# A change to a kernel

A Trainium2 kernel in raw Bass. Each change is traced through the code before it is run; then its result is given, and at the end why.

## The inputs

From the reference program:

~~~python
D_MODEL = 1024
BATCH = 1
SEQ = 1024
DEPTH = 1
DEC_BATCH = 1
DEC_SEQ = 512
PAST_LEN = 128
D_MIX = D_MODEL
HEAD_DIM = 64
CONV_W = 3 * D_MIX // 8
FOURIER_W = D_MIX // 4
SGU_W = D_MIX - CONV_W - FOURIER_W
CONV_HEADS = CONV_W // HEAD_DIM
FOURIER_GROUPS = FOURIER_W // HEAD_DIM
SGU_HEADS = SGU_W // HEAD_DIM
CONV_K = 3
CHUNK = 128
IN_W = 3 * CONV_W + FOURIER_W + 2 * SGU_W
SPLITS = (CONV_W, 2 * CONV_W, 3 * CONV_W, 3 * CONV_W + FOURIER_W, 3 * CONV_W + FOURIER_W + SGU_W)
N_EXPERTS = 16
CAPACITY_FACTOR = 2
D_EXPERT = D_MODEL
N_MOD = 6
EPS = 1e-6
kernel_name = 'hybrid_parallel_conv_fourier_sgu_ec_moe_encoder'
_drawn_inputs = setup_inputs
def setup_inputs(seed: int = 0) -> dict:
    key = jax.random.key(seed)
    ks = jax.random.split(key, 24)
    nrm = jax.random.normal
    f32 = jnp.float32
    return {
        'x_prompt': nrm(ks[0], (BATCH, SEQ, D_MODEL), f32),
        'x_sample': nrm(ks[1], (DEC_BATCH, DEC_SEQ, D_MODEL), f32),
        'c_prompt': nrm(ks[2], (BATCH, D_MODEL), f32),
        'c_sample': nrm(ks[3], (DEC_BATCH, D_MODEL), f32),
        'w_ada': nrm(ks[4], (DEPTH, D_MODEL, N_MOD * D_MODEL), f32) * (0.5 * D_MODEL ** -0.5),
        'b_ada': nrm(ks[5], (DEPTH, N_MOD * D_MODEL), f32) * 0.02,
        'g_mix': 1.0 + 0.02 * nrm(ks[6], (DEPTH, D_MODEL), f32),
        'w_in': nrm(ks[7], (DEPTH, D_MODEL, IN_W), f32) * D_MODEL ** -0.5,
        'conv_w': nrm(ks[8], (DEPTH, CONV_K, CONV_W), f32) * CONV_K ** -0.5,
        'g_sgu': 1.0 + 0.02 * nrm(ks[9], (DEPTH, SGU_W), f32),
        'w_spatial': nrm(ks[10], (DEPTH, SGU_HEADS, CHUNK, CHUNK), f32) * CHUNK ** -0.5,
        'b_spatial': 1.0 + 0.02 * nrm(ks[11], (DEPTH, SGU_HEADS, CHUNK), f32),
        'g_grp': 1.0 + 0.02 * nrm(ks[12], (DEPTH, D_MIX), f32),
        'w_out': nrm(ks[13], (DEPTH, D_MIX, D_MODEL), f32) * D_MIX ** -0.5,
        'g_ffn': 1.0 + 0.02 * nrm(ks[14], (DEPTH, D_MODEL), f32),
        'w_router': nrm(ks[15], (DEPTH, D_MODEL, N_EXPERTS), f32) * D_MODEL ** -0.5,
        'w_gate': nrm(ks[16], (DEPTH, N_EXPERTS, D_MODEL, D_EXPERT), f32) * D_MODEL ** -0.5,
        'w_up': nrm(ks[17], (DEPTH, N_EXPERTS, D_MODEL, D_EXPERT), f32) * D_MODEL ** -0.5,
        'w_down': nrm(ks[18], (DEPTH, N_EXPERTS, D_EXPERT, D_MODEL), f32) * D_EXPERT ** -0.5,
        'g_final': 1.0 + 0.02 * nrm(ks[19], (D_MODEL,), f32),
    }
def setup_inputs(seed=0):
    import zlib
    import numpy as np
    out = dict(_drawn_inputs(seed))
    spreads = {}
    factors = {'g_mix': 5.952,
     'g_sgu': 8.0,
     'b_spatial': 8.0,
     'g_grp': 8.0,
     'g_ffn': 8.0,
     'g_final': 2.829}
    for name, (base, spread) in spreads.items():
        noise = np.random.default_rng([zlib.crc32(name.encode()), seed]).standard_normal(out[name].shape)
        drawn = base * np.exp(spread * noise) if base else spread * noise
        out[name] = __import__('jax').numpy.asarray(drawn.astype(out[name].dtype))
    for name, factor in factors.items():
        out[name] = (out[name] * factor).astype(out[name].dtype)
    return out
~~~

## The kernel

This version passes the check below. Parts that the changes do not touch are left out, as marked.

~~~python
import numpy as np
import concourse.bass as bass
from concourse import mybir
P = 128
D = 1024
KB = D // P
W = (1024, 512)
BASE = (0, W[0])
TOK = sum(W)
NT = TOK // P
GT = 4
GW = GT * P
NG = tuple(w // GW for w in W)
# ... lines 14 to 16 left out
HD = 64
N_SGU = SGU_W // HD
COL = {"zb": 0, "zc": CONV_W, "za": 2 * CONV_W, "zf": 3 * CONV_W, "zu": 3 * CONV_W + FOUR_W,
       "zv": 3 * CONV_W + FOUR_W + SGU_W}
EPS = 1e-6
NE = 16
CAP_P, CAP_S = 2 * W[0] // NE, 2 * W[1] // NE
# ... lines 24 to 29 stand in the diff
RAW = 4
SPL = 6
FB = D // P
F32, F32R, U32 = mybir.dt.float32, mybir.dt.float32r, mybir.dt.uint32
ACT = mybir.ActivationFunctionType
ALU = mybir.AluOpType
# ... lines 36 to 42 stand in the diff
            ("ab", 0), ("zu", 1), ("zu", 2)]
    if s:
        return out
    mixed = []
# ... lines 47 to 59 stand in the diff
                out += [("ada", i, q) for q in range(4)]
            elif kind in COL:
                out.append(("wi", s, kind, i))
        if s == 0:
            out += [("wo", b) for b in range(KB - 1)] + [("dft", 0, 0), ("dft", 0, 1), ("wo", KB - 1)]
            out += [("dft", 0, m) for m in range(2, TL[0])]
        else:
            out += [("dft", 1, m) for m in range(TL[1])]
# ... lines 68 to 74 stand in the diff
        r = []
# ... lines 76 to 82 stand in the diff
                jobs.append((("ada", i), "dve"))
            elif kind == "ab":
                jobs += [(("ab", s, t), "act" if t % 2 else "dve") for t in range(TL[s])]
            else:
                jobs += [((kind, s, i, g), who[kind]) for g in range(NG[s])]
        if s:
            jobs.append((("idx", 0), "dve"))
        jobs += [(("sv", s, i, g), "dve") for i in range(3) for g in range(NG[s])]
        jobs += [(("even", s, fb), "act") for fb in range(2)] + [(("odd", s, fb), "dve") for fb in range(2)]
        for t in range(TL[s]):
            jobs += [(("out", s, t, k, h), "act" if k == 0 else "dve") for k in range(3) for h in range(2)]
# ... lines 94 to 117 left out
def encoder_kernel(nc, a, y_p, y_s):
    K = 1024
    base = (nc.sbuf_base + 63) // 64 * 64
    def at(name, offset, shape, dt=F32):
        return nc.alloc_sbuf_tensor_at(name, [P] + shape, dt, offset=base + int(offset))
    def pair(name, offsets, shape, dt=F32):
        return [at(f"{name}{s}", offsets[s] * K, shape(W[s]), dt) for s in range(2)]
    hT = pair("hT", (0, 0), lambda w: [2, KB, w], F32R)
    Yhl = pair("Yhl", (0, 0), lambda w: [KB, 2, w], F32R)
    Y = pair("Y", (64, 64), lambda w: [KB, w])
    wring = pair("wring", (96, 40), lambda w: [RS, 2, D], F32R)
    silw = at("silw", 120 * K, [KB, P], F32R)
    stage = at("stage", 124 * K, [2, GW])
    wo = at("wo", 96 * K, [KB, 2, D], F32R)
    xg = pair("xg", (128, 32), lambda w: [w // GW, GT, D])
    ht_a = pair("ht_a", (160, 64), lambda w: [2, GW])
    ht_d = pair("ht_d", (164, 68), lambda w: [2, GW])
    xjunk = pair("xjunk", (168, 80), lambda w: [D])
    zc_sb = pair("zc_sb", (128, 80), lambda w: [w])
    a_pad = pair("a_pad", (132, 82), lambda w: [w + 2])
    cv = pair("cv", (137, 85), lambda w: [w])
# ... lines 139 to 145 stand in the diff
    sqt = [pair("sqt0", (180, 174), lambda w: [w]), pair("sqt1", (160, 160), lambda w: [w])]
    wraw = at("wraw", 184 * K, [RS, D])
    svt = at("svt", 196 * K, [GW])
    e_sb = at("e_sb", 196 * K, [GW])
    ada_lo = at("ada_lo", 196 * K, [GW])
    rows = at("rows", 196 * K, [P])
    gtm_b = at("gtm_b", 164 * K, [D])
    shf_b = at("shf_b", 168 * K, [D])
    gsf_b = at("gsf_b", 172 * K, [D])
    gffn_b = at("gffn_b", 176 * K, [D])
    h2T = at("h2T", 176 * K, [4, GW])
# ... lines 157 to 160 left out
    L = at("L", 162 * K, [GT, 2, 32])
# ... lines 162 to 182 left out
    fin = at("fin", 32 * K, [NT, D])
    fjunk = at("fjunk", 80 * K, [D])
    top = [198 * K]
    def small(name, shape, dt=F32):
        t = at(name, top[0], shape, dt)
        n = 4
        for x in shape:
            n *= x
        top[0] += (n + 31) // 32 * 32
        return t
    ident = small("ident_sb", [P])
# ... lines 194 to 200 stand in the diff
    rsx = small("rsx", [NT])
    ssv = small("ssv", [NT])
    ssy = small("ssy", [NT, 3])
    rsy = small("rsy", [NT, 3])
    ss2 = small("ss2", [NT])
    rs2 = small("rs2", [NT])
    ssf = small("ssf", [NT])
    rsf = small("rsf", [NT])
    wrt = small("wrt", [KB, NE])
    chs = small("chs", [2, P])
    wspT = small("wspT", [N_SGU, P])
# ... lines 212 to 217 left out
    smax = small("smax", [TL[0]])
    tick = small("tick", [2])
    assert base + top[0] <= nc.sbuf_usable_end, (base + top[0], nc.sbuf_usable_end)
    ps = nc.alloc_psum_tensor("ps", [P, 8, GW], F32)
    mod_d = nc.dram_tensor("mod_d", [2, 6 * D], F32).ap()
    h2_d = nc.dram_tensor("h2_d", [TOK, D], F32).ap()
    acc_d = nc.dram_tensor("acc_d", [TOK, D], F32).ap()
    sem = nc.alloc_semaphore
    def sems(*names):
        return [sem(n) for n in names]
    jobs = bank_jobs()
# ... lines 229 to 239 stand in the diff
        eng.wait_ge(drained[drainer[key]], nth[key])
    def bank(*key):
        return ps[:, index[key] % 8, :]
    stream = weight_stream()
    raw_n = {c: n for n, c in enumerate(stream)}
    split_n = {c: n for n, c in enumerate(c for c in stream if c[0] != "dft")}
    ring = [c for c in stream if c[0] in ("ada", "wi")]
    ring_n = {c: n for n, c in enumerate(ring)}
    first_s = min(n for n, c in enumerate(ring) if c[:2] == ("wi", 1))
    ada_parts = {c: n for n, c in enumerate(c for c in ring if c[0] == "ada" and c[2] < 3)}
    dft_n = {c: n for n, c in enumerate(c for c in stream if c[0] == "dft" and (c[2] + 1) % (TL[c[1]] // 2))}
    ws_in = [sem(f"ws_in{i}") for i in range(RS)]
    ws_hi, ws_lo, ada_part_used, dft_used = sems("ws_hi", "ws_lo", "ada_part_used", "dft_used")
# ... lines 253 to 255 left out
    def wait_used(eng, c):
        if c in ada_parts:
            eng.wait_ge(ada_part_used, ada_parts[c] + 1)
        elif c[0] == "ada":
            wait_filled(eng, "ada", c[1])
        else:
            wait_filled(eng, c[2], c[1], c[3], NG[c[1]] - 1)
    def wait_h2t_slot(eng, s, g, b):
        n = T0[s] // GT + g
        if b >= 4:
            eng.wait_ge(lg_used, (KB - 1) * n + b - 3)
        elif n:
# ... lines 268 to 276 stand in the diff
    gfin_in, fin_in, fin_out = sem("gfin_in"), [sem(f"fin_in{i}") for i in range(NT)], sem("fin_out")
    xe_in, scattered = sems("xe_in", "scattered")
    sp_tick, pool_tick = sems("sp_tick", "pool_tick")
    dve_step, act_step = sems("dve_step", "act_step")
    ones_set, silw_zero, silc_ready, silw_hi, silw_ready = sems(
        "ones_set", "silw_zero", "silc_ready", "silw_hi", "silw_ready")
    ssx_ready, var_x, std_x, xn_ready = sems("ssx_ready", "var_x", "std_x", "xn_ready")
    gsm_ready, ht_mod, hT_hi, hT_lo, ada_lo_ready = sems(
        "gsm_ready", "ht_mod", "hT_hi", "hT_lo", "ada_lo_ready")
    var_v, std_v, v_ready, pads_set = sems("var_v", "std_v", "v_ready", "pads_set")
    y_hi, y_lo, sq_done, sq_added, var_y, std_y, rsy_ready = sems(
        "y_hi", "y_lo", "sq_done", "sq_added", "var_y", "std_y", "rsy_ready")
    gsf_ready, x2_ready, ss2_ready, var_2, std_2, h2_ready = sems(
        "gsf_ready", "x2_ready", "ss2_ready", "var_2", "std_2", "h2_ready")
    lg_used, lgt_zero, exp_in, exp_out, aff_ready, topk_ready, routed = sems(
        "lg_used", "lgt_zero", "exp_in", "exp_out", "aff_ready", "topk_ready", "routed")
    w_hi, w_split = sems("w_hi", "w_split")
    t_filled, t_hi, t_lo = sems("t_filled", "t_hi", "t_lo")
    gu_filled, lo_copied, gu_summed = sems("gu_filled", "lo_copied", "gu_summed")
    silu_done, hid_done, hid_hi, hid_lo = sems("silu_done", "hid_done", "hid_hi", "hid_lo")
    d_used, ysl_copied, ye_sum, ye_ready, ye_free = sems("d_used", "ysl_copied", "ye_sum", "ye_ready", "ye_free")
    gate_cur, idx_cur = sems("gate_cur", "idx_cur")
    ssf_ready, var_f, std_f, rsf_ready, fin_ready = sems("ssf_ready", "var_f", "std_f", "rsf_ready", "fin_ready")
# ... lines 300 to 307 left out
    w_in, w_ada, w_out = a["w_in"][0], a["w_ada"][0], a["w_out"][0]
# ... lines 309 to 311 left out
    def load_chunk(eng, e, j):
        slot = raw[:, j % RAW, :]
        if j < 8:
            src = (w_g, w_u)[j % 2][e, :, :, CW * (j // 2):CW * (j // 2 + 1)]
            dst = slot.rearrange("p (k f) -> p k f", k=KB)
        else:
            src = w_d[e, :, 2 * (j - 8):2 * (j - 8) + 2, :]
            dst = slot.rearrange("p (k f) -> p k f", k=2)
        eng.dma_start(dst, src).then_inc(raw_in[j % RAW], 16)
    with nc.Block() as block:
        @block.sync
        def _(sp):
            for name, at_row, n in (("c_prompt", V_C, 8), ("c_sample", V_C + 8, 8), ("g_mix", V_GMIX, 8),
                                    ("g_grp", V_GGRP, 8), ("g_sgu", V_GSGU, 3)):
                sp.dma_start(rows[at_row:at_row + n, :], a[name].rearrange("a (b n) -> (a b) n", n=P)
                             ).then_inc(rows_in, 16)
            sp.dma_start(rows[V_CONV:V_CONV + 9, :], a["conv_w"].rearrange("a k (b n) -> (a k b) n", n=P)
                         ).then_inc(rows_in, 16)
            def load_stream(n):
                c = stream[n]
                if n >= RS:
                    before = stream[n - RS]
                    if before in dft_n:
                        sp.wait_ge(dft_used, dft_n[before] + 1)
                    elif before[0] == "dft":
                        wait_filled(sp, ("even", "odd")[2 * before[2] // TL[before[1]]], before[1], 1)
                    else:
                        sp.wait_ge(ws_lo, split_n[before] + 1)
                slot = wraw[:, n % RS, :]
                if c[0] == "ada":
                    _, j, q = c
                    src = w_ada[2 * P * q:2 * P * (q + 1), GW * j:GW * (j + 1)].rearrange("(k p) n -> p k n", p=P)
                    slot = slot.rearrange("p (k n) -> p k n", k=2)
                elif c[0] == "wi":
                    col = COL[c[2]] + P * c[3]
                    src = w_in[:, col:col + P].rearrange("(k p) n -> p k n", p=P)
                    slot = slot.rearrange("p (k n) -> p k n", k=KB)
                elif c[0] == "wo":
                    src = w_out[P * c[1]:P * (c[1] + 1), :]
                else:
                    src = a[f"dft_{c[1]}"][c[2]].rearrange("p a n -> p (a n)")
                    slot = slot[:, 0:W[c[1]]]
                sp.dma_start(slot, src).then_inc(ws_in[n % RS], 16)
            def load_x(s, g):
                sp.dma_start(xg[s][:, g, :, :], x_of[s][GW * g:GW * (g + 1), :].rearrange("(t p) d -> p t d", p=P)
                             ).then_inc(x_in[2 * s + g], 16)
            def load_xr(tt):
                sp.dma_start(xr[:, tt % 2, :], x_rows(tt)).then_inc(xr_in[tt % 2], 16)
            n_next = [0]
            def stream_until(c):
                stop = len(stream) if c is None else raw_n[c]
# ... lines 363 to 373 stand in the diff
                sp.wait_ge(y_lo, KB * (s + 1))
                load_xr(T0[s])
                load_xr(T0[s] + 1)
                for col, dst, arrived in ((2 * D, gtm_b, gtm_in), (3 * D, shf_b, ffn_in), (4 * D, gsf_b, ffn_in)):
                    sp.dma_start(dst[:, :], mod_d[s:s + 1, col:col + D].to_broadcast([P, D])).then_inc(arrived, 16)
                sp.dma_start(gffn_b[:, :], a["g_ffn"].to_broadcast([P, D])).then_inc(ffn_in, 16)
                if s == 0:
                    for n in range(RS):
                        load_stream(n_next[0])
                        n_next[0] += 1
                else:
                    for s2 in range(2):
                        sp.dma_start(gtf_b[:, s2, :], mod_d[s2:s2 + 1, 5 * D:6 * D].to_broadcast([P, D])
                                     ).then_inc(gtf_in, 16)
                    for j in range(RAW):
                        load_chunk(sp, 0, j)
                for t in range(TL[s]):
                    tt = T0[s] + t
                    sp.wait_ge(h2_ready, tt + 1)
                    sp.dma_start(acc_d[P * tt:P * (tt + 1), :], x2[:, tt % 2, :]).then_inc(x2_out[tt % 2], 16)
                    sp.dma_start(h2_d[P * tt:P * (tt + 1), :], h2[:, tt % GT, :]).then_inc(h2_out[tt % GT], 16)
                    if t + 2 < TL[s]:
                        load_xr(tt + 2)
                if s == 0:
                    wait_filled(sp, "out", 0, TL[0] - 1, 2, 1)
                    load_x(1, 0)
            with sp.Fori(0, NE - 1) as e:
                for j in range(N_CH):
                    sp.wait_ge(w_split, e * N_CH + (j + 1))
                    sp.sem_inc(sp_tick, 1)
# ... lines 404 to 407 left out
            for j in range(N_CH - RAW):
                sp.wait_ge(w_split, (NE - 1) * N_CH + j + 1)
                load_chunk(sp, NE - 1, j + RAW)
            sp.dma_start(gfin_b[:, :], a["g_final"].rearrange("(a n) -> a n", a=1).to_broadcast([P, D])
                         ).then_inc(gfin_in, 16)
            sp.wait_ge(ye_free, NE + 1)
            for tt in range(NT):
                sp.dma_start(fin[:, tt, :], acc_d[P * tt:P * (tt + 1), :]).then_inc(fin_in[tt], 16)
            for tt in range(NT):
                sp.wait_ge(fin_ready, tt + 1)
                sp.dma_start(out_rows(tt), fin[:, tt, :]).then_inc(fin_out, 16)
            sp.wait_ge(fin_out, 16 * NT)
        @block.gpsimd
# ... lines 421 to 442 stand in the diff
                pool.wait_ge(idx_cur, copies)
                pool.sem_inc(pool_tick, 1)
                pool.indirect_dma_start(xe[:, 0, :], None, h2_d, bass.IndirectOffsetOnAxis(ap=icur[:, 0:1], axis=0)
                                        ).then_inc(xe_in, 16)
# ... lines 447 to 449 left out
            def scatter(e, copies):
# ... lines 451 to 455 left out
                pool.indirect_dma_start(acc_d, bass.IndirectOffsetOnAxis(ap=iscat[:, 0:1], axis=0), ye[:, 0, :],
                                        None, compute_op=ALU.add).then_inc(scattered, 16)
                pool.indirect_dma_start(acc_d, bass.IndirectOffsetOnAxis(ap=iscat[0:CAP_S, 1:2], axis=0),
                                        ye[0:CAP_S, 1, :], None, compute_op=ALU.add).then_inc(scattered, 16)
# ... lines 460 to 474 left out
        def _(act):
            n_step, n_split = [0], [0]
            def step(ins):
                ins.then_inc(act_step, 1)
                n_step[0] += 1
            def after_step():
                act.wait_ge(act_step, n_step[0])
            def drain(ins, *key):
                assert drainer[key] == "act"
                ins.then_inc(drained["act"], 1)
            def split_hi(c):
                n = raw_n[c]
                act.wait_ge(ws_in[n % RS], 16 * (n // RS + 1))
                if c[0] == "wo":
                    dst = wo[:, c[1], 0, :]
                    if c[1] == 3:
                        act.wait_ge(mod_out, 16 * N_ADA)
                    if c[1] == KB - 1:
                        wait_filled(act, "sv", 0, 2, NG[0] - 1)
                else:
                    dst = slot_of(c)[:, 0, :]
                    if ring_n[c] >= RS:
                        wait_used(act, ring[ring_n[c] - RS])
                act.activation(dst, wraw[:, n % RS, :], ACT.Copy).then_inc(ws_hi, 1)
            def split_ahead(chunks):
                last = ring_n[chunks[-1]] + 2
                end = len(ring) if ring_n[chunks[0]] >= first_s else first_s
                while n_split[0] <= min(last, end - 1):
                    split_hi(ring[n_split[0]])
                    n_split[0] += 1
            act.dma_start(ident[:, :], a["ident"]).then_inc(small_in, 16)
            act.dma_start(chs[:, :, :], a["dft_head"]).then_inc(small_in, 16)
            act.dma_start(wrt[:, :, :], a["w_router"][0].rearrange("(k p) n -> p k n", p=P)).then_inc(small_in, 16)
            act.dma_start(wsp6[:, :, :], a["w_spatial"][0].rearrange("h p q -> p h q")).then_inc(wsp_in, 16)
            wait_drained(act, "vec")
            act.activation(silc[:, :], VT[:, V_C:V_C + 16], ACT.Silu).then_inc(silc_ready, 1)
            act.wait_ge(silc_ready, 1)
            act.wait_ge(silw_zero, 1)
# ... lines 513 to 520 stand in the diff
                act.wait_ge(x_in[2 * s + g], 16)
                if s:
                    for i in range(GT):
                        act.wait_ge(h2_out[i], 16 * TL[0] // GT)
                for t in range(tt, tt + GT):
                    if t:
                        act.wait_ge(ssx_ready, t)
                    act.activation(xjunk[s][:, :], xg[s][:, g, t % GT, :], ACT.Square,
                                   accum_out=ssx[:, t:t + 1]).then_inc(ssx_ready, 1)
                act.wait_ge(var_x, tt // GT + 1)
                act.activation(rsx[:, tt:tt + GT], rsx[:, tt:tt + GT], ACT.Sqrt).then_inc(std_x, 1)
            def hT_drains(s, g):
                act.wait_ge(gsm_ready, 2)
                cols = slice(GW * g, GW * (g + 1))
                n_even = (s * NG[0] + g) * KB // 2
                for b in range(KB):
                    i = n_even + b // 2
                    if b % 2:
                        act.wait_ge(ht_mod, i + 1)
                        act.activation(hT[s][:, 0, b, cols], ht_d[s][:, (b // 2) % 2, :], ACT.Copy).then_inc(hT_hi, 1)
                    else:
                        wait_filled(act, "hT", s, g, b)
# ... lines 543 to 548 left out
                        drain(act.activation(hT[s][:, 0, b, cols], tmp, ACT.Copy), "hT", s, g, b)
            def mixers(s):
                for kind, i in z_steps(s):
# ... lines 552 to 554 left out
                    if kind == "ada":
                        ada_drain(i)
                    for g in range(NG[s]):
                        cols = slice(GW * g, GW * (g + 1))
                        if kind == "zc":
# ... lines 560 to 562 left out
                            drain(act.activation(zc_sb[s][:, cols], bank("zc", s, i, g), ACT.Copy), "zc", s, i, g)
# ... lines 564 to 592 left out
            def mixers_end(s):
# ... lines 594 to 607 left out
                for fb in range(2):
# ... lines 609 to 611 left out
                    drain(act.activation(e_sb[:, 0:half], bank("even", s, fb)[:, 0:half], ACT.Copy), "even", s, fb)
# ... lines 613 to 624 left out
            def router_drains(s, g):
                for b in range(0, KB, 2):
                    wait_filled(act, "h2T", s, g, b)
                    wait_h2t_slot(act, s, g, b)
                    drain(act.activation(h2T[:, b % 4, :], bank("h2T", s, g, b), ACT.Copy), "h2T", s, g, b)
# ... lines 630 to 632 left out
                drain(act.activation(lgT[32 * g:32 * g + NE, :], bank("lg", s, g)[0:NE, :], ACT.Copy), "lg", s, g)
            def residual(s):
                for t in range(TL[s]):
                    tt = T0[s] + t
                    for h in range(2):
# ... lines 638 to 640 left out
                        drain(act.activation(x2[:, tt % 2, GW * h:GW * (h + 1)], bank("out", s, t, 0, h), ACT.Copy,
# ... lines 642 to 649 left out
                    act.wait_ge(var_2, tt + 1)
                    act.activation(rs2[:, tt:tt + 1], rs2[:, tt:tt + 1], ACT.Sqrt).then_inc(std_2, 1)
                router_drains(s, NG[s] - 1)
            def softmax_exp(s):
# ... lines 654 to 664 stand in the diff
            mixers_end(0)
            residual(0)
            softmax_exp(0)
            x_stats(1, 0)
# ... lines 669 to 726 left out
        def _(pe):
            order = [0]
            def open_bank(*key):
                n = index[key]
                assert n == order[0], (key, n, order[0])
                order[0] += 1
                if n >= 8:
                    wait_drained(pe, *jobs[n - 8][0])
                return ps[:, n % 8, :]
            def fill(ins):
# ... lines 737 to 742 stand in the diff
                    c = ("ada", j, q)
                    pe.wait_ge(ws_lo, split_n[c] + 1)
                    for k in range(2):
                        for part in range(2):
                            ins = mm(out, silw[:, 2 * q + k, :], slot_of(c)[:, part, GW * k:GW * (k + 1)],
                                     q == k == part == 0, q == 3 and k == part == 1)
                    fill(ins) if q == 3 else ins.then_inc(ada_part_used, 1)
            def x_blocks(s):
# ... lines 751 to 756 stand in the diff
                        fill(tr)
            def w_in_block(s, kind, i):
                c = ("wi", s, kind, i)
                out = [open_bank(kind, s, i, g) for g in range(NG[s])]
                pe.wait_ge(ws_lo, split_n[c] + 1)
                for k in range(KB):
                    cols = slice(P * k, P * (k + 1))
                    for w, h in ((0, 0), (0, 1), (1, 0)):
                        for g in range(NG[s]):
                            last = k == KB - 1 and w == 1
                            ins = mm(out[g], slot_of(c)[:, w, cols], hT[s][:, h, k, GW * g:GW * (g + 1)],
# ... lines 768 to 770 left out
            def mixers(s):
                for b in (KB - 2, KB - 1):
                    wait_drained(pe, "hT", s, NG[s] - 1, b)
                pe.wait_ge(hT_lo, (T0[s] + TL[s]) // GT * KB // 2)
                for kind, i in z_steps(s):
# ... lines 776 to 779 left out
                    elif kind == "vt":
                        for g in range(NG[s]):
                            wait_drained(pe, "zv", s, i, g)
                            out = open_bank("vt", s, i, g)
                            for t in range(GT):
                                tr = pe.transpose(out[:, P * t:P * (t + 1)],
                                                  vF[s][:, (NG[s] * i + g) % 2, P * t:P * (t + 1)], ident[:, :])
                            fill(tr)
                    else:
                        wait_drained(pe, "zf", s, 1, NG[s] - 1)
                        for t in range(TL[s]):
# ... lines 791 to 793 left out
                            for fb in range(2):
                                ins = pe.matmul(out[:, 2 * P * fb:2 * P * (fb + 1)],
# ... lines 796 to 798 left out
            def gating(s):
                pe.wait_ge(v_ready, T0[s] + TL[s])
                wait_drained(pe, "wsp", 1)
                for i in range(3):
                    for g in range(NG[s]):
                        out = open_bank("sv", s, i, g)
                        for t in range(GT):
                            for q in range(2):
                                h = 2 * i + q
                                ins = pe.matmul(out[HD * q:HD * (q + 1), P * t:P * (t + 1)],
# ... lines 809 to 811 left out
            def sequence_dft(s):
# ... lines 813 to 815 left out
                for par, name in enumerate(("even", "odd")):
                    out = [open_bank(name, s, fb) for fb in range(2)]
                    for m in range(tiles * par, tiles * (par + 1)):
# ... lines 819 to 821 left out
                        for fb in range(2):
                            for ab in range(2):
                                ins = mm(out[fb][:, 0:half], AB[s][:, m, fb, ab, :],
# ... lines 825 to 830 left out
            def w_out_tile(s, t):
                tile = slice(P * t, P * (t + 1))
                for k, blocks in enumerate((range(0, 3), range(3, 5), range(5, 8))):
                    out = [open_bank("out", s, t, k, h) for h in range(2)]
                    if t == 0:
                        pe.wait_ge(y_lo, KB * s + (3, 8, 6)[k])
                        if s == 0:
                            pe.wait_ge(ws_lo, split_n["wo", blocks[-1]] + 1)
                    for b in blocks:
                        for y, w in ((0, 0), (0, 1), (1, 0)):
                            for h in range(2):
                                last = b == blocks[-1] and y == 1
                                ins = mm(out[h], Yhl[s][:, b, y, tile], wo[:, b, w, GW * h:GW * (h + 1)],
# ... lines 844 to 846 left out
            def router(s, g):
                pe.wait_ge(h2_ready, T0[s] + GT * (g + 1))
                lg = ps[:, index["lg", s, g] % 8, :]
                for b in range(KB + 2):
                    if b < KB:
                        out = open_bank("h2T", s, g, b)
                        for t in range(GT):
                            tr = pe.transpose(out[:, P * t:P * (t + 1)], h2[:, t, P * b:P * (b + 1)], ident[:, :])
                        fill(tr)
                    if b >= 2:
                        wait_drained(pe, "h2T", s, g, b - 2)
                        if b == 2:
                            wait_drained(pe, *jobs[index["lg", s, g] - 8][0])
                        ins = pe.matmul(lg[0:NE, :], wrt[:, b - 2, :], h2T[:, (b - 2) % 4, :], start=b == 2,
                                        stop=b == KB + 1)
                        if b < KB + 1:
                            ins.then_inc(lg_used, 1)
                assert order[0] == index["lg", s, g]
                order[0] += 1
                fill(ins)
            def index_columns(s):
                pe.wait_ge(topk_ready, s + 1)
                out = open_bank("idx", s)
                cap = CAPS[s]
                pe.transpose(out[0:cap, 0:NE], vals[0:NE, 0:cap], ident[0:NE, 0:NE])
                fill(pe.transpose(out[0:cap, NE:2 * NE], idxf[0:NE, 0:cap], ident[0:NE, 0:NE]))
            pe.wait_ge(rows_in, 16 * 6)
# ... lines 874 to 886 stand in the diff
                for i, h in enumerate(heads):
                    tr = pe.transpose(out[:, P * i:P * (i + 1)], wsp6[:, h, :], ident[:, :])
                fill(tr)
            for s in range(2):
# ... lines 891 to 895 left out
                for t in range(TL[s]):
                    w_out_tile(s, t)
                    if t == 0:
# ... lines 899 to 901 left out
                        for n in range(3 * TL[s]):
                            ins = pe.matmul(out[:, n:n + 1], SQ[s][:, n % 3, P * (n // 3):P * (n // 3 + 1)], ones[:, :],
# ... lines 904 to 908 left out
                wait_drained(pe, "lg", s, NG[s] - 1)
                out = open_bank("lt", s)
                for t in range(GT):
                    tr = pe.transpose(out[:, 64 * t:64 * (t + 1)], lgT[0:64, P * t:P * (t + 1)], ident[0:64, 0:64])
# ... lines 913 to 916 left out
                for g in range(NG[s]):
                    out = open_bank("aff", s, g)
                    for t in range(GT):
                        tr = pe.transpose(out[0:NE, P * t:P * (t + 1)], affm[:, GT * g + t, :], ident[:, :])
                    fill(tr)
            index_columns(1)
            def tokens(e):
                pe.wait_ge(xe_in, e * 32 + 32)
                for k in range(4):
                    for i in range(2):
                        cols = slice(P * (2 * k + i), P * (2 * k + i + 1))
                        pe.transpose(ps[:, k, CAP * i:CAP * i + CAP_P], xe[:, 0, cols], ident[:, :])
                        tr = pe.transpose(ps[:, k, CAP * i + CAP_P:CAP * (i + 1)], xe[0:CAP_S, 1, cols],
# ... lines 930 to 988 left out
        def _(dve):
            n_step, n_split = [0], [0]
            def step(ins):
                ins.then_inc(dve_step, 1)
                n_step[0] += 1
            def after_step():
                dve.wait_ge(dve_step, n_step[0])
            def drain(ins, *key):
                ins.then_inc(drained[drainer[key]], 1)
# ... lines 998 to 1002 left out
            def split_ahead(chunks):
                last = ring_n[chunks[-1]] + 2
                end = len(ring) if ring_n[chunks[0]] >= first_s else first_s
                while n_split[0] <= min(last, end - 1):
                    split_lo(ring[n_split[0]])
                    n_split[0] += 1
            wait_filled(dve, "vec")
            drain(dve.tensor_copy(VT[:, :], bank("vec")[:, 0:V_N]), "vec")
            dve.wait_ge(silw_hi, 1)
            dve.tensor_tensor(silw[:, :, 64:66], silc[:, :].rearrange("p (s k) -> p k s", s=2),
                              silw[:, :, 0:2].bitcast(F32), ALU.subtract).then_inc(silw_ready, 1)
# ... lines 1014 to 1025 stand in the diff
                dve.wait_ge(ssx_ready, tt + GT)
                r = rsx[:, tt:tt + GT]
                dve.tensor_scalar(r, ssx[:, tt:tt + GT], 1.0 / D, EPS, ALU.mult, ALU.add).then_inc(var_x, 1)
                dve.wait_ge(std_x, tt // GT + 1)
                step(dve.reciprocal(r, r))
                after_step()
                for t in range(GT):
                    x = xg[s][:, g, t, :]
                    dve.tensor_scalar(x, x, rsx[:, tt + t:tt + t + 1], None, ALU.mult).then_inc(xn_ready, 1)
            def hT_drains(s, g):
                cols = slice(GW * g, GW * (g + 1))
                n = (T0[s] // GT + g) * KB // 2
                for i in range(KB // 2):
                    b = 2 * i + 1
                    tmp = ht_d[s][:, i % 2, :]
                    wait_filled(dve, "hT", s, g, b)
                    dve.tensor_scalar(tmp, bank("hT", s, g, b), gsm[:, s, b:b + 1], modT[:, s, b:b + 1],
                                      ALU.mult, ALU.add).then_inc(ht_mod, 1)
                    wait_drained(dve, "hT", s, g, b - 1)
                    dve.tensor_tensor(hT[s][:, 1, b - 1, cols], ht_a[s][:, i % 2, :],
                                      hT[s][:, 0, b - 1, cols].bitcast(F32), ALU.subtract).then_inc(hT_lo, 1)
                    dve.wait_ge(hT_hi, n + i + 1)
                    drain(dve.tensor_tensor(hT[s][:, 1, b, cols], tmp, hT[s][:, 0, b, cols].bitcast(F32),
# ... lines 1049 to 1057 left out
            def ab_and_v(s):
                r = ssv[:, T0[s]:T0[s] + TL[s]]
                wait_drained(dve, "vt", s, 2, NG[s] - 1)
# ... lines 1061 to 1066 left out
                dve.tensor_scalar(r, r, 1.0 / SGU_W, EPS, ALU.mult, ALU.add).then_inc(var_v, 1)
# ... lines 1068 to 1076 left out
            def mixers(s, between):
# ... lines 1078 to 1080 left out
                for kind, i in z_steps(s):
# ... lines 1082 to 1086 left out
                    for g in range(NG[s]):
                        cols = slice(GW * g, GW * (g + 1))
# ... lines 1089 to 1108 left out
            def gating(s):
                dve.wait_ge(bsp_in, 16 * N_SGU)
                for i in range(3):
                    for g in range(NG[s]):
                        cols = slice(GW * g, GW * (g + 1))
# ... lines 1114 to 1216 left out
            def softmax(s):
# ... lines 1218 to 1225 left out
                for i in range(n * GT):
                    t, g = i // n, i % n
                    ins = dve.tensor_scalar(L2[:, t, g, :], L[:, t, g, 0:NE], smax[:, i:i + 1], None, ALU.subtract)
                    step(ins) if i < n * GT - 1 else ins.then_inc(exp_in, 1)
# ... lines 1230 to 1235 left out
                for i in range(n * GT):
                    t, g = i // n, i % n
                    ins = dve.tensor_scalar(affm[:, GT * g + t, :], L2[:, t, g, :], smax[:, i:i + 1], None, ALU.mult)
                    step(ins) if i < n * GT - 1 else ins.then_inc(aff_ready, 1)
            def aff_drains(s):
                for g in range(NG[s]):
                    wait_filled(dve, "aff", s, g)
                    drain(dve.tensor_copy(aff[0:NE, GW * g:GW * (g + 1)], bank("aff", s, g)[0:NE, :]), "aff", s, g)
                wait_drained(dve, "aff", s, NG[s] - 1)
# ... lines 1245 to 1254 left out
            def chosen(s):
                cap = CAPS[s]
                wait_filled(dve, "idx", s)
                if s:
                    step(dve.memset(gates[cap:P, s, :], 0.0))
                    step(dve.memset(rowid[cap:P, s, :], 0))
                    after_step()
                dve.tensor_copy(gates[0:cap, s, :], bank("idx", s)[0:cap, 0:NE]).then_inc(routed, 1)
                dve.tensor_scalar(rowid[0:cap, s, :], bank("idx", s)[0:cap, NE:2 * NE], float(BASE[s]), None, ALU.add
                                  ).then_inc(routed, 1)
# ... lines 1265 to 1282 stand in the diff
                wait_filled(dve, "wsp", n)
                drain(dve.tensor_copy(wspT[:, h0:h1, :].rearrange("p a n -> p (a n)"),
                                      bank("wsp", n)[:, 0:P * (h1 - h0)]), "wsp", n)
            mixers(0, lambda: None)
# ... lines 1287 to 1289 left out
            x_norm(1, 0)
# ... lines 1291 to 1323 left out
            def outputs(e):
# ... lines 1325 to 1329 left out
                for n in range(2):
                    cols = slice(GW * n, GW * (n + 1))
# ... lines 1332 to 1393 left out
~~~

## The check

Each version is built for the chip and then run in the instruction-level simulator with its race detector on. The run must end, and the outputs must be finite and agree with the reference within bounds. A version can fail by a data race, a semaphore race, a deadlock, NaN or inf, wrong values, a read of memory that it has not written, or a refusal by the build. The simulator fills memory that was never written with NaN and refuses most reads of bytes that still belong to an earlier tile.

## Change 1, to the kernel above

~~~diff
--- before.py
+++ after.py
@@ -24,6 +24,7 @@
 CAP = CAP_P + CAP_S
 CAPS = (CAP_P, CAP_S)
 N_ADA = 6 * D // GW
+N_MIX = 2 * D // GW
 RS = 3
 CW = 256
 N_CH = 12
@@ -36,7 +37,7 @@
 AX = mybir.AxisListType
 V_C, V_GMIX, V_GGRP, V_CONV, V_GSGU, V_N = 0, 16, 24, 32, 41, 44
 def z_steps(s):
-    out, blocks, ada = [], 0, 4
+    out, blocks, ada = [], 0, N_MIX
     for i in range(3):
         out += [("zc", i), ("za", i), ("zb", i)]
     out += [("zv", 0), ("zv", 1), ("vt", 0), ("zv", 2), ("vt", 1), ("zf", 0), ("vt", 2), ("zf", 1), ("zu", 0),
@@ -47,13 +48,13 @@
     for n, step in enumerate(out):
         mixed.append(step)
         blocks += step[0] in COL
-        if 2 * (ada - 3) <= blocks and out[min(n + 1, len(out) - 1)][0] != "vt":
+        if 2 * (ada - N_MIX + 1) <= blocks and out[min(n + 1, len(out) - 1)][0] != "vt":
             mixed.append(("ada", ada))
             ada += 1
     assert ada == N_ADA
     return mixed
 def weight_stream():
-    out = [("ada", j, i) for j in range(4) for i in range(4)]
+    out = []
     for s in range(2):
         for kind, i in z_steps(s):
             if kind == "ada":
@@ -68,7 +69,9 @@
     return out
 def bank_jobs():
     who = {"zc": "act", "za": "dve", "zb": "dve", "zf": "act", "zu": "act", "zv": "act", "vt": "dve"}
-    jobs = [(("vec",), "dve")] + [(("ada", j), "dve") for j in range(4)] + [(("mod",), "dve")]
+    jobs = [(("vec",), "dve")]
+    for j in range(N_MIX):
+        jobs += [(("ada", j), "dve")] + ([(("mod", j - 1), "dve_mod")] if j else [])
     def x_blocks(s):
         return [(("hT", s, g, b), "act" if b % 2 == 0 else "dve") for g in range(NG[s]) for b in range(KB)]
     def router(s, g):
@@ -76,7 +79,9 @@
         for b in range(KB):
             r.append((("h2T", s, g, b), "act" if b % 2 == 0 else "dve"))
         return r + [(("lg", s, g), "act")]
-    jobs += x_blocks(0) + [(("wsp", 0), "dve"), (("wsp", 1), "dve")]
+    jobs += x_blocks(0)
+    jobs.insert(jobs.index((("hT", 0, 0, 4), "act")), (("mod", N_MIX - 1), "dve_mod"))
+    jobs += [(("wsp", 0), "dve"), (("wsp", 1), "dve")]
     for s in range(2):
         for kind, i in z_steps(s):
             if kind == "ada":
@@ -139,7 +144,8 @@
     zfT = pair("zfT", (142, 88), lambda w: [2, w])
     vF = pair("vF", (150, 92), lambda w: [2, GW])
     vjunk = pair("vjunk", (132, 82), lambda w: [SGU_W])
-    brow = at("brow", 76 * K, [GW])
+    brow = at("brow", 76 * K, [4, GW])
+    ada_w = at("ada_w", 0, [N_MIX, KB, GW])
     v = pair("v", (156, 160), lambda w: [w // P, SGU_W])
     AB = pair("AB", (168, 168), lambda w: [w // P, 2, 2, P])
     SQ = pair("SQ", (168, 168), lambda w: [3, w])
@@ -194,7 +200,6 @@
     ones = small("ones", [1])
     VT = small("VT", [V_N])
     silc = small("silc", [16])
-    modrow = small("modrow", [P])
     modT = small("modT", [2, 16])
     gsm = small("gsm", [2, KB])
     ssx = small("ssx", [NT])
@@ -229,11 +234,11 @@
     index = {k: n for n, (k, _) in enumerate(jobs)}
     drainer = dict(jobs)
     nth = {}
-    for who in ("act", "dve", "dve_sums"):
+    for who in ("act", "dve", "dve_sums", "dve_mod"):
         nth |= {k: n + 1 for n, k in enumerate(k for k, w in jobs if w == who)}
     bank_filled = sem("bank_filled")
     drained = {"act": sem("bank_drained_by_act"), "dve": sem("bank_drained_by_dve"),
-               "dve_sums": sem("bank_of_sums_drained")}
+               "dve_sums": sem("bank_of_sums_drained"), "dve_mod": sem("bank_of_mod_drained")}
     def wait_filled(eng, *key):
         eng.wait_ge(bank_filled, index[key] + 1)
     def wait_drained(eng, *key):
@@ -268,9 +273,10 @@
             wait_filled(eng, "lg", *((s, g - 1) if g else (s - 1, NG[s - 1] - 1)))
     def chunks_of(s, kind, i):
         return [("ada", i, q) for q in range(4)] if kind == "ada" else [("wi", s, kind, i)] if kind in COL else []
-    rows_in, brow_in, small_in, wsp_in, bsp_in = sems("rows_in", "brow_in", "small_in", "wsp_in", "bsp_in")
+    rows_in, small_in, wsp_in, bsp_in = sems("rows_in", "small_in", "wsp_in", "bsp_in")
+    brow_in, ada_in = [sem(f"brow_in{i}") for i in range(4)], [sem(f"ada_in{i}") for i in range(2 * N_MIX)]
     x_in = [sem(f"x_in{i}") for i in range(3)]
-    mod_out, modrow_in, gtm_in, ffn_in, gtf_in = sems("mod_out", "modrow_in", "gtm_in", "ffn_in", "gtf_in")
+    mod_out, gtm_in, ffn_in, gtf_in = sems("mod_out", "gtm_in", "ffn_in", "gtf_in")
     xr_in = [sem(f"xr_in{i}") for i in range(2)]
     x2_out, h2_out = [sem(f"x2_out{i}") for i in range(2)], [sem(f"h2_out{i}") for i in range(GT)]
     raw_in = [sem(f"raw_in{i}") for i in range(RAW)]
@@ -363,11 +369,13 @@
                 while n_next[0] < stop:
                     load_stream(n_next[0])
                     n_next[0] += 1
-            stream_until(("ada", 0, 3))
-            load_x(0, 0)
-            stream_until(("ada", 1, 2))
-            load_x(0, 1)
-            stream_until(("ada", 3, 0))
+            for n in range(2 * N_MIX):
+                j, h = n // 2, n % 2
+                src = w_ada[GW * h:GW * (h + 1), GW * j:GW * (j + 1)].rearrange("(k p) n -> p k n", p=P)
+                sp.dma_start(ada_w[:, j, 4 * h:4 * h + 4, :], src).then_inc(ada_in[n], 16)
+                if n in (3, 5):
+                    load_x(0, (n - 3) // 2)
+            stream_until(ring[RS])
             for s in range(2):
                 stream_until(None if s else ("wi", 1, "zc", 0))
                 wait_filled(sp, "ssq", s)
@@ -421,22 +429,20 @@
         def _(pool):
             pool.memset(ones[:, :], 1.0).then_inc(ones_set, 1)
             pool.memset(silw[:, :, :].bitcast(F32), 0.0).then_inc(silw_zero, 1)
+            def load_bias(j):
+                for s in range(2):
+                    pool.dma_start(brow[s:s + 1, j % 4, :], a["b_ada"][0:1, GW * j:GW * (j + 1)]
+                                   ).then_inc(brow_in[j % 4], 16)
+            for j in range(4):
+                load_bias(j)
             for h in range(N_SGU):
                 pool.dma_start(bsp[HD * (h % 2):HD * (h % 2) + HD, h // 2, :],
                                a["b_spatial"][0, h:h + 1, :].to_broadcast([HD, P])).then_inc(bsp_in, 16)
             for j in range(N_ADA):
-                cols = slice(GW * j, GW * (j + 1))
-                if j:
-                    wait_drained(pool, "ada", j - 1)
-                for s in range(2):
-                    pool.dma_start(brow[s:s + 1, :], a["b_ada"][0:1, cols]).then_inc(brow_in, 16)
                 wait_drained(pool, "ada", j)
-                pool.dma_start(mod_d[:, cols], stage[0:2, j % 2, :]).then_inc(mod_out, 16)
-                if j == 3:
-                    pool.wait_ge(mod_out, 16 * (j + 1))
-                    for s in range(2):
-                        pool.dma_start(modrow[16 * s:16 * s + 16, :],
-                                       mod_d[s, 0:2 * D].rearrange("(j n) -> j n", n=P)).then_inc(modrow_in, 16)
+                pool.dma_start(mod_d[:, GW * j:GW * (j + 1)], stage[0:2, j % 2, :]).then_inc(mod_out, 16)
+                if j + 4 < N_ADA:
+                    load_bias(j + 4)
             def gather(e, copies):
                 pool.tensor_copy(icur[:, :], rowid[:, :, bass.ds(e, 1)].rearrange("p a b -> p (a b)")
                                  ).then_inc(idx_cur, 1)
@@ -513,8 +519,7 @@
             act.activation(silw[:, :, 0:2], silc[:, :].rearrange("p (s k) -> p k s", s=2), ACT.Copy).then_inc(silw_hi, 1)
             def ada_drain(j):
                 wait_filled(act, "ada", j)
-                if j:
-                    wait_drained(act, "ada", j - 1)
+                wait_drained(act, "ada", j - 1)
                 act.activation(ada_lo[0:2, :], bank("ada", j)[64:66, :], ACT.Copy).then_inc(ada_lo_ready, 1)
             def x_stats(s, g):
                 tt = T0[s] + GT * g
@@ -654,11 +659,9 @@
                 act.wait_ge(exp_in, s + 1)
                 n = NG[s]
                 act.activation(L2[:, :, 0:n, :], L2[:, :, 0:n, :], ACT.Exp).then_inc(exp_out, 1)
-            for j in range(4):
-                split_ahead([("ada", j, q) for q in range(4)])
-                ada_drain(j)
-                if j < 2:
-                    x_stats(0, j)
+            for g in range(NG[0]):
+                x_stats(0, g)
+            split_ahead([ring[0]])
             for g in range(NG[0]):
                 hT_drains(0, g)
             mixers(0)
@@ -737,6 +740,19 @@
                 ins.then_inc(bank_filled, 1)
             def mm(out, lhsT, rhs, start, stop):
                 return pe.matmul(out, lhsT, rhs, start=start, stop=stop, skip_group_check=True)
+            def ada_first(j):
+                out = open_bank("ada", j)
+                for k in range(KB):
+                    if k % 4 == 0:
+                        pe.wait_ge(ada_in[2 * j + k // 4], 16)
+                    ins = pe.matmul(out[0:2, :], silc[:, k:16:KB], ada_w[:, j, k, :], start=k == 0, stop=k == KB - 1)
+                fill(ins)
+            def mod_columns(j):
+                wait_drained(pe, "ada", j)
+                out = open_bank("mod", j)
+                for m in range(GT):
+                    tr = pe.transpose(out[:, 2 * m:2 * m + 2], stage[0:2, j % 2, P * m:P * (m + 1)], ident[0:2, 0:2])
+                fill(tr)
             def ada(j):
                 out = open_bank("ada", j)
                 for q in range(4):
@@ -751,6 +767,8 @@
                 for g in range(NG[s]):
                     pe.wait_ge(xn_ready, T0[s] + GT * (g + 1))
                     for b in range(KB):
+                        if s == g == 0 and b == 4:
+                            mod_columns(N_MIX - 1)
                         out = open_bank("hT", s, g, b)
                         for t in range(GT):
                             tr = pe.transpose(out[:, P * t:P * (t + 1)], xg[s][:, g, t, P * b:P * (b + 1)], ident[:, :])
@@ -874,13 +892,13 @@
             pe.wait_ge(small_in, 16 * 3)
             out = open_bank("vec")
             fill(pe.transpose(out[:, 0:V_N], rows[0:V_N, :], ident[0:V_N, 0:V_N]))
+            pe.wait_ge(silc_ready, 1)
+            for j in range(N_MIX):
+                ada_first(j)
+                if j:
+                    mod_columns(j - 1)
+            x_blocks(0)
             pe.wait_ge(silw_ready, 1)
-            for j in range(4):
-                ada(j)
-            pe.wait_ge(modrow_in, 32)
-            out = open_bank("mod")
-            fill(pe.transpose(out[:, 0:32], modrow[0:32, :], ident[0:32, 0:32]))
-            x_blocks(0)
             pe.wait_ge(wsp_in, 16)
             for n, heads in enumerate((range(4), range(4, N_SGU))):
                 out = open_bank("wsp", n)
@@ -1014,12 +1032,16 @@
             def ada_drain(j):
                 cols = stage[0:2, j % 2, :]
                 wait_filled(dve, "ada", j)
-                dve.wait_ge(brow_in, 32 * (j + 1))
+                dve.wait_ge(brow_in[j % 4], 32 * (j // 4 + 1))
                 if j >= 2:
                     dve.wait_ge(mod_out, 16 * (j - 1))
-                step(dve.tensor_tensor(cols, bank("ada", j)[0:2, :], brow[0:2, :], ALU.add))
+                plus_bias = dve.tensor_tensor(cols, bank("ada", j)[0:2, :], brow[0:2, j % 4, :], ALU.add)
+                if j < N_MIX:
+                    drain(plus_bias, "ada", j)
+                    return
+                step(plus_bias)
                 after_step()
-                dve.wait_ge(ada_lo_ready, j + 1)
+                dve.wait_ge(ada_lo_ready, j - N_MIX + 1)
                 drain(dve.tensor_tensor(cols, cols, ada_lo[0:2, :], ALU.add), "ada", j)
             def x_norm(s, g):
                 tt = T0[s] + GT * g
@@ -1265,18 +1287,23 @@
                 dve.wait_ge(routed, 2 * (s + 1))
                 drain(dve.memset(tick[:, 0:1], 0.0), "idx", s)
                 wait_drained(dve, "idx", s)
-            for j in range(4):
-                split_ahead([("ada", j, q) for q in range(4)])
+            def mod_drain(j):
+                wait_filled(dve, "mod", j)
+                drain(dve.tensor_copy(modT[:, :, 4 * j:4 * j + 4].rearrange("p s m -> p m s"),
+                                      bank("mod", j)[:, 0:8].rearrange("p (m s) -> p m s", s=2)), "mod", j)
+            for j in range(N_MIX):
                 ada_drain(j)
-                if j < 2:
-                    x_norm(0, j)
-            wait_filled(dve, "mod")
-            drain(dve.tensor_copy(modT[:, :, :].rearrange("p a n -> p (a n)"), bank("mod")[:, 0:32]), "mod")
-            wait_drained(dve, "mod")
+                if j:
+                    mod_drain(j - 1)
+                if j >= 2:
+                    x_norm(0, j - 2)
+            mod_drain(N_MIX - 1)
+            wait_drained(dve, "mod", N_MIX - 1)
             for s in range(2):
                 dve.scalar_tensor_tensor(out=gsm[:, s, :], in0=modT[:, s, 8:16], scalar=1.0,
                                          in1=VT[:, V_GMIX:V_GMIX + KB], op0=ALU.add, op1=ALU.mult).then_inc(gsm_ready, 1)
             dve.wait_ge(gsm_ready, 2)
+            split_ahead([ring[0]])
             for g in range(NG[0]):
                 hT_drains(0, g)
             for n, (h0, h1) in enumerate(((0, 4), (4, N_SGU))):
~~~

### Trace

1. The diff in order.
- `N_MIX = 2 * D // GW` = 4.
- `z_steps`: 4 and 3 become `N_MIX` and `N_MIX - 1`.
- `weight_stream`: the 16 first ada chunks go.
- `bank_jobs`: one "mod" job becomes four, drained by "dve_mod"; `("mod", 3)` goes before `("hT", 0, 0, 4)`.
- `brow` grows to [4, 512]; `ada_w` [4, 8, 512] is new at 0; `modrow` goes.
- Semaphores: `brow_in` x4, `ada_in` x8, "dve_mod"; `modrow_in` goes.
- SP: eight loads into `ada_w`, x loads among them, then `stream_until(ring[RS])`.
- Pool: bias loads four ahead; the modrow round trip through `mod_d` goes.
- ACT: `ada_drain` only for j >= 4; x_stats, then `split_ahead([ring[0]])`.
- PE: `ada_first`, `mod_columns`; `silw_ready` waited later.
- DVE: short drains for j < 4, `mod_drain`, new order.

2. z_steps and the stream. The old test `2 * (ada - 3)` equals `2 * (ada - 4 + 1)`, so z_steps is unchanged: zc0, za0, ada 4, zb0 and so on. The stream is now wi zc0, wi za0, (ada,4,0), (ada,4,1)... `ring[3]` is (ada,4,1), so SP loads n = 0, 1, 2, none of which takes the `n >= RS` wait. The later call for s = 0 loads the rest behind `ws_lo`, or, into the slots of DFT chunks, behind `dft_used` or the even bank's fill. Positions come from `raw_n`, `split_n` and `ring_n`, rebuilt from the new list. `ada_parts` counts (ada, j >= 4, q < 3), and only `ada(j)` for j >= 4 increments `ada_part_used`; the counts agree.

3. Bank order. Jobs: vec 0, ada0 1, ada1 2, mod0 3, ada2 4, mod1 5, ada3 6, mod2 7, hT b0..b3 8..11, mod3 12, hT b4 13. PE opens vec, ada_first(0), ada_first(1), mod 0, ada 2, mod 1, ada 3, mod 2, then x_blocks, which opens mod 3 at `b == 4`. The `n == order[0]` assert holds at each. Later jobs move by 3 banks, but the printed uses go through `index[...] % 8` and `jobs[n - 8]`, which are relative.

4. Can the PE and DVE wait on each other? hT b0..b3 (8..11) wait for vec, ada0, ada1, mod0. mod 3 (12) waits for ada2; b4..b6 (13..15) wait for mod1, ada3, mod2; b7 (16) waits for hT b0, which ACT drains after `gsm_ready` >= 2. That needs mod 3, already filled at 12. DVE runs ada0, ada1, mod0, ada2, mod1, x_norm(0,0), ada3, mod2, x_norm(0,1), mod3. x_norm needs ACT's statistics, and ACT's x_stats needs only `x_in` and `var_x`. `mod_columns(0)` waits for ada0's drain, which DVE does first. PE's wait for `xn_ready` 4 before hT b0 is met by x_norm(0,0), which nothing after ada 2 and mod 1 holds. There is no cycle.

5. Drain counts. "dve_mod" gets nth 1..4 and DVE drains mod 0..3 in that order. The "dve" list is vec, ada0..ada3, then hT odd blocks, and DVE drains those in that order. Taking mod 3 out of the "dve" list matters, since hT b1 and b3 precede it in jobs but are drained after it; the separate semaphore handles that.

6. Is `ada_first` numerically right? `ada_w[:, j, 4h + k]` holds rows 512h + 128k + p. `silc[:, k:16:KB]` takes columns k and k + 8, the two conditions, so lhsT is [128, 2], rhs [128, 512], out [2, 512]: one bank, both operands F32, written to PSUM. Start is at k = 0, stop at k = 7; `ada_in[2j]` and `ada_in[2j+1]` are each waited to 16 at k = 0 and 4, one semaphore per load. `silc_ready` is waited before. Full fp32 replaces the split product, so no low half is needed and `ada_drain` may return after adding bias.

7. Transposed columns. Input `stage[0:2, j%2, 128m:...]` is [2, 128] and gives [128, 2] at columns 2m..2m+1. The Trainium skill's PSUM page says a first_mm clears bits, not data, so four transposes in one bank keep their results. `mod_drain` reads columns (m s) and writes `modT[:, s, 4j + m]`. j = 0, 1 fill 0..7, j = 2, 3 fill 8..15, as `gsm` expects. `wait_drained(dve, "mod", 3)` comes before `gsm` reads it.

8. Is `stage` overwritten while PE reads it? ada_drain(2) writes slot 0, last read by mod 0. It waits for fill index 4 + 1 = 5, and mod 0 filled at 4. ada 3 waits for 7, mod 1 filled at 6. ada 4 and 5 come after mod 2 and 3 on PE. The outgoing DMA is held by `mod_out` 16 * (j - 1). Two of these DMAs can be in flight on that semaphore, and the DMA page warns of mixed counts there. The old loop had just that pair open at just that wait and passed the check, so the change adds no new overlap.

9. Bias. `load_bias(j + 4)` is issued after `wait_drained(pool, "ada", j)`, so slot j % 4 has been read. DVE waits 32 * (j // 4 + 1): 32, 64, 96 for j = 0, 4, 8, two DMAs per use. Increments of the next use cannot come before the wait has passed.

10. `brow` bytes: 4 * 2 KiB, 76K..84K. Y0 starts at 64K with 4 KiB per block, so this is blocks 3 and 4, which by the W_out grouping (0-2, 3-4, 5-7) are the Fourier blocks; block 5 starts at exactly 84K. Their values come from the even and odd banks, after every ada job. ACT's and DVE's exact writes are left out, but PE opens even only after jobs eight earlier are drained, past ada 11. `a_pad1` and `zc_sb1` also lie here, inside Y0 block 4 but for the last 8 bytes of `a_pad1`, which lie in block 5, so their use must follow Y0's. The placement of `wsp6` and `bsp` is left out; the printed lines show no clash.

11. `ada_w` takes 4 * 8 * 512 * 4 = 64 KiB, 0..64K, exactly hT0. hT0 is written by ACT after `gsm_ready` 2 and by DVE after it too; that needs mod 3 filled, behind ada_first(3) on PE, whose matmuls complete in program order. At the start no printed tensor in 0..64K is in use: `xg1`, `wring1` and hT1 are second-stream buffers. `wraw` (184K), `xg0` (128K) and `stage` (124K) lie elsewhere.

12. ACT and the removed waits. ACT's `ada_drain(4)` waits for ada 3 drained and raises `ada_lo_ready` to 1; DVE waits for j - 4 + 1 = 1. `split_ahead([ring[0]])` splits chunks 0..2 on ACT and DVE, none needing `wait_used`. `silw_ready` is still waited before the first `ada(4)`. `modrow` has no printed reader left, and `mod_out` still ends at 16 * 12 for the wo block 3 wait.

13. Weighing. No fault was found in order, counts, shapes or bytes. The riskiest new access is hT0 written over `ada_w`, closed by `act.wait_ge(gsm_ready, 2)` behind mod 3. What remains is the unseen placement of a few early buffers in 78K..84K. The forecast is a pass.

Verdict before the run: it passes the check (chance of passing: 87 in 100).

### Result

The version failed with a semaphore race.

~~~text
SemaphoreRace: DVE (I-5375) waits for semaphore $131 mod_out >= 16, which can be met by Pool (I-589) (incremented it to 16) and also by Pool (I-593) (incremented it to 32): on hardware the wait may pass after either.
~~~

## Trying a fix

DVE's `mod_out` >= 16 is `ada_drain(2)`, which wants the store of `stage` slot 0. Pool (I-589) is the j = 0 store (to 16) and Pool (I-593) the j = 1 store (to 32). Step 8 saw this pair but cleared it by the old loop. There the bias loads of ada 1 followed store 0 on Pool's queue, and DVE waited for them before draining ada 1, which released store 1; their completion increments land behind store 0's on every engine. `load_bias(j)` four ahead removed that link, so both stores may fill the count together. The same holds for every `16 * (j - 1)`. A repair must order each store's increment after the earlier ones. A Pool wait before each store does so for all j and keeps the total of 16 * 12, which ACT waits for; two semaphores would change that total.

~~~diff
--- before.py
+++ after.py
@@ -441,4 +441,6 @@
             for j in range(N_ADA):
                 wait_drained(pool, "ada", j)
+                if j:
+                    pool.wait_ge(mod_out, 16 * j)
                 pool.dma_start(mod_d[:, GW * j:GW * (j + 1)], stage[0:2, j % 2, :]).then_inc(mod_out, 16)
                 if j + 4 < N_ADA:
~~~

Store j now starts only after `mod_out` has reached 16 * j, so the uncounted store j - 1 in DVE's wait for 16 * (j - 1) comes after all the counted ones. Pool waits only for stores already issued, whose source is drained, so no cycle arises. Bias loads stay four ahead and the total is unchanged. What remains is a second fault hidden behind this one, such as an early buffer in 76K..84K whose placement is not printed. Chance of passing: 82 in 100.

The patched version passed the check.

The run confirms that the reported race is gone and that no second fault hid behind it in the check; the patched version was not run on a chip. The Pool wait cures the fault. It keeps the biases four ahead, but stores j - 1 and j can no longer be in flight together, and `load_bias(j + 4)` is queued behind that wait. A Pool wait is not the only repair, so the sentence that a repair must order each store's increment after the earlier ones is too wide. With one semaphore per `stage` slot, the next store on a slot's semaphore would be issued only after the DVE wait that did not count it; DVE's counts and ACT's wait for `16 * N_ADA` would then have to be split over the two.

## Why change 1 failed

Where equal DMA increments share a semaphore, one that a wait did not count is safe only if it is ordered after the wait or after the counted increments. The DMA page of the Trainium skill gives the reason: completions of two DMAs in flight on one semaphore mix. It also supplies the old protection, since every SWDGE engine posts an increment behind its own earlier writes. On a chip, DVE could overwrite `stage` slot 0 while its store still reads it (not run).

The trace in hindsight. Step 8 saw two stores open on `mod_out` and cited the page's warning, then closed with "The old loop had just that pair open at just that wait and passed the check". That was assumed: in the removed Pool lines the bias loads of ada 1 stood between the two stores, and DVE waited for them. The conclusion of step 8, that the change adds no new overlap, was therefore false. The warning should have been followed by asking what orders store 1 after store 0 in the new code.

Step 9 checked the new bias loads only for reuse of their own slots and semaphores. It did not ask what the old `brow_in` wait had also proved. The bank indices of steps 3 and 4 recount correctly. The patched version puts the missing order into Pool's own loop, so it no longer depends on where the bias loads stand.

To carry over. When DMA loads are moved ahead of stores on the same queue, check whether the wait on a load had also shown an earlier store complete. Then recheck every wait on a counter that those stores share.
